# Folding the modulation row strips: two PE transposes and a Vector reduction in place of the fold matmul

A Trainium2 kernel in raw Bass, reviewed for correctness before it was run.

## The reference

~~~python
import jax, jax.numpy as jnp
from jax import lax
import numpy as np
D_MODEL = 1024
BATCH = 1
SEQ = 128
DEPTH = 2
DEC_BATCH = 1
DEC_SEQ = 256
PAST_LEN = 128
GRID_W = 64
N_HEADS_A = 8
N_KV_A = 2
HD_A = 64
Q_BLOCK = 128
ROPE_THETA = 10000.0
N_HEADS_B = 4
DK_B = 64
DV_B = 128
GK_RANK = 16
GK_NORMALIZER = 16.0
GLA_CHUNK = 64
N_HEADS_C = 8
HD_C = 64
W_LORA = 64
A_LORA = 64
G_LORA = 128
GN_EPS = 64e-5
NORM_EPS = 1e-6
WIDTH_A = N_HEADS_A * HD_A
KV_A = N_KV_A * HD_A
WIDTH_BK = N_HEADS_B * DK_B
WIDTH_BV = N_HEADS_B * DV_B
WIDTH_C = N_HEADS_C * HD_C
N_BRANCH = 3
D_FF = ((8 * D_MODEL + 3 * 256 - 1) // (3 * 256)) * 256
OFF_QA = 0
OFF_KA = OFF_QA + WIDTH_A
OFF_VA = OFF_KA + KV_A
OFF_QB = OFF_VA + KV_A
OFF_KB = OFF_QB + WIDTH_BK
OFF_VB = OFF_KB + WIDTH_BK
OFF_GB = OFF_VB + WIDTH_BV
OFF_GKF = OFF_GB + WIDTH_BV
OFF_GKB = OFF_GKF + GK_RANK
OFF_C = OFF_GKB + GK_RANK
C_COLS = 3 * WIDTH_C + 2 * W_LORA + 2 * A_LORA + G_LORA
OFF_GATE = OFF_C + C_COLS
N_IN = OFF_GATE + N_BRANCH * D_MODEL
C_R = 0
C_K = C_R + WIDTH_C
C_V = C_K + WIDTH_C
C_WF = C_V + WIDTH_C
C_WB = C_WF + W_LORA
C_AF = C_WB + W_LORA
C_AB = C_AF + A_LORA
C_G = C_AB + A_LORA
kernel_name = 'hybrid_diffusion_prefix_gqa_gla_rwkv7_step'
def rms_norm(x, g, eps=NORM_EPS):
    xf = x.astype(jnp.float32)
    y = xf * lax.rsqrt(jnp.mean(xf * xf, axis=-1, keepdims=True) + eps)
    return (y * g.astype(jnp.float32)).astype(x.dtype)
def flip_t(a):
    return jnp.flip(a, axis=1)
def axial_rope(x):
    T = x.shape[1]
    rows = T // GRID_W
    t = jnp.arange(rows * GRID_W)
    row = (t // GRID_W).astype(jnp.float32)
    col = (t % GRID_W).astype(jnp.float32)
    n_pairs = HD_A // 4
    inv = ROPE_THETA ** (-jnp.arange(n_pairs, dtype=jnp.float32) / n_pairs)
    ang = jnp.concatenate([row[:, None] * inv, col[:, None] * inv], axis=-1)
    cos = jnp.cos(ang)[None, :, None, :]
    sin = jnp.sin(ang)[None, :, None, :]
    xp = x.astype(jnp.float32).reshape(x.shape[:-1] + (HD_A // 2, 2))
    x0, x1 = xp[..., 0], xp[..., 1]
    out = jnp.stack([x0 * cos - x1 * sin, x0 * sin + x1 * cos], axis=-1)
    return out.reshape(x.shape).astype(x.dtype)
def block_attention(q, k, v):
    B, Tq, H, hd = q.shape
    G = H // N_KV_A
    nb = Tq // Q_BLOCK
    qb = q.reshape(B, nb, Q_BLOCK, N_KV_A, G, hd).transpose(1, 0, 2, 3, 4, 5)
    scale = hd ** -0.5
    def one_block(qblk):
        s = jnp.einsum('bqkgd,bskd->bkgqs', qblk, k, preferred_element_type=jnp.float32) * scale
        p = jax.nn.softmax(s, axis=-1)
        return jnp.einsum('bkgqs,bskd->bqkgd', p.astype(v.dtype), v)
    o = lax.map(one_block, qb)
    return o.transpose(1, 0, 2, 3, 4, 5).reshape(B, Tq, H * hd)
def gla_chunked(q, k, v, log_a, s0):
    B, T, H, dk = q.shape
    dv = v.shape[-1]
    n = T // GLA_CHUNK
    def chunks(a):
        return a.astype(jnp.float32).reshape(B, n, GLA_CHUNK, H, a.shape[-1]).transpose(1, 0, 3, 2, 4)
    causal = jnp.tril(jnp.ones((GLA_CHUNK, GLA_CHUNK), dtype=bool))[:, :, None]
    def step(s, inp):
        qc, kc, vc, gc = inp
        b = jnp.cumsum(gc, axis=2)
        o_inter = jnp.einsum('bhcd,bhde->bhce', qc * jnp.exp(b), s)
        rel = jnp.where(causal, b[:, :, :, None, :] - b[:, :, None, :, :], -jnp.inf)
        att = jnp.sum(qc[:, :, :, None, :] * kc[:, :, None, :, :] * jnp.exp(rel), axis=-1)
        o_intra = jnp.einsum('bhij,bhje->bhie', att, vc)
        b_last = b[:, :, -1:, :]
        s_new = jnp.exp(b_last[:, :, 0, :])[..., None] * s + jnp.einsum('bhcd,bhce->bhde', kc * jnp.exp(b_last - b), vc)
        return s_new, o_inter + o_intra
    s_fin, o = lax.scan(step, s0.astype(jnp.float32), (chunks(q), chunks(k), chunks(v), chunks(log_a)))
    return o.transpose(1, 0, 3, 2, 4).reshape(B, T, H, dv), s_fin
def rwkv7_scan(r, decay, k, v, a_vec, b_vec, s0):
    def step(s, inp):
        rt, wt, kt, vt, at, bt = inp
        sa = jnp.einsum('bhij,bhj->bhi', s, at)
        s = s * wt[:, :, None, :] + sa[..., None] * bt[:, :, None, :] + vt[..., None] * kt[:, :, None, :]
        return s, jnp.einsum('bhij,bhj->bhi', s, rt)
    seq = tuple(z.astype(jnp.float32).transpose(1, 0, 2, 3) for z in (r, decay, k, v, a_vec, b_vec))
    s_fin, y = lax.scan(step, s0.astype(jnp.float32), seq)
    return y.transpose(1, 0, 2, 3), s_fin
def centred_shift(u, mu):
    prev = jnp.pad(u[:, :-1], ((0, 0), (1, 0), (0, 0)))
    nxt = jnp.pad(u[:, 1:], ((0, 0), (0, 1), (0, 0)))
    return u + mu * (0.5 * (prev + nxt) - u)
def trunk_layer(x, cond, lp, ctx):
    (w_ada, b_ada, g_mix, g_ffn, w_in, q_gain, k_gain, gk_w2, gk_b, gla_gain,
     mu_c, w0, w2, a0, a2, g2, k_k, k_a, r_k, lnx_w, lnx_b,
     w_po_a, w_po_b, w_po_c, w_out, w_ffn_in, w_ffn_out) = lp
    B, T, _ = x.shape
    latent = ctx is not None
    mod = (jax.nn.silu(cond) @ w_ada + b_ada)[:, None, :]
    sh1, sc1, gt1, sh2, sc2, gt2 = jnp.split(mod, 6, axis=-1)
    h = rms_norm(x, g_mix) * (1 + sc1) + sh1
    p = h @ w_in
    qa = rms_norm(p[..., OFF_QA:OFF_KA].reshape(B, T, N_HEADS_A, HD_A), q_gain)
    ka = rms_norm(p[..., OFF_KA:OFF_VA].reshape(B, T, N_KV_A, HD_A), k_gain)
    va = p[..., OFF_VA:OFF_QB].reshape(B, T, N_KV_A, HD_A)
    if latent:
        keys = jnp.concatenate([ctx[0].astype(x.dtype), axial_rope(ka)], axis=1)
        vals = jnp.concatenate([ctx[1].astype(x.dtype), va], axis=1)
        o_a = block_attention(axial_rope(qa), keys, vals)
    else:
        o_a = block_attention(qa, ka, va)
    qb = p[..., OFF_QB:OFF_KB].reshape(B, T, N_HEADS_B, DK_B) * (DK_B ** -0.5)
    kb = p[..., OFF_KB:OFF_VB].reshape(B, T, N_HEADS_B, DK_B)
    vb = p[..., OFF_VB:OFF_GB].reshape(B, T, N_HEADS_B, DV_B)
    gb = p[..., OFF_GB:OFF_GKF]
    def log_decay(lr, d):
        z = (lr @ gk_w2[d] + gk_b[d]).astype(jnp.float32)
        return (jax.nn.log_sigmoid(z) / GK_NORMALIZER).reshape(B, T, N_HEADS_B, DK_B)
    lg_f = log_decay(p[..., OFF_GKF:OFF_GKB], 0)
    lg_b = log_decay(p[..., OFF_GKB:OFF_C], 1)
    if latent:
        sg_f0, sg_b0 = ctx[2][:, 0], ctx[2][:, 1]
    else:
        sg_f0 = jnp.zeros((B, N_HEADS_B, DK_B, DV_B), jnp.float32)
        sg_b0 = sg_f0
    ob_f, sg_f = gla_chunked(qb, kb, vb, lg_f, sg_f0)
    ob_b, sg_b = gla_chunked(flip_t(qb), flip_t(kb), flip_t(vb), flip_t(lg_b), sg_b0)
    o_b = (ob_f + flip_t(ob_b)).astype(x.dtype)
    o_b = rms_norm(o_b, gla_gain).reshape(B, T, WIDTH_BV) * jax.nn.silu(gb)
    pc = centred_shift(p[..., OFF_C:OFF_GATE], mu_c)
    heads = lambda z: z.reshape(B, T, N_HEADS_C, HD_C)
    r = heads(pc[..., C_R:C_K]).astype(jnp.float32)
    kc = pc[..., C_K:C_V]
    vc = heads(pc[..., C_V:C_WF]).astype(jnp.float32)
    kkf = heads(kc * k_k).astype(jnp.float32)
    kk = kkf * lax.rsqrt(jnp.sum(kkf * kkf, axis=-1, keepdims=True) + 1e-12)
    def dir_terms(d, wlr, alr):
        wl = (w0[d] + jnp.tanh(wlr) @ w2[d]).astype(jnp.float32)
        decay = jnp.exp(-jnp.exp(-jax.nn.softplus(-wl) - 0.5))
        a = jax.nn.sigmoid((a0[d] + alr @ a2[d]).astype(jnp.float32))
        kd = kc.astype(jnp.float32) * (1 + (a - 1) * k_a.astype(jnp.float32))
        return heads(decay), heads(a), heads(kd)
    dec_f, a_f, kd_f = dir_terms(0, pc[..., C_WF:C_WB], pc[..., C_AF:C_AB])
    dec_b, a_b, kd_b = dir_terms(1, pc[..., C_WB:C_AF], pc[..., C_AB:C_G])
    if latent:
        sr_f0, sr_b0 = ctx[3][:, 0], ctx[3][:, 1]
    else:
        sr_f0 = jnp.zeros((B, N_HEADS_C, HD_C, HD_C), jnp.float32)
        sr_b0 = sr_f0
    y_f, sr_f = rwkv7_scan(r, dec_f, kd_f, vc, -kk, kk * a_f, sr_f0)
    y_b, sr_b = rwkv7_scan(flip_t(r), flip_t(dec_b), flip_t(kd_b), flip_t(vc),
                           flip_t(-kk), flip_t(kk * a_b), sr_b0)
    y = y_f + flip_t(y_b)
    mean = jnp.mean(y, axis=-1, keepdims=True)
    var = jnp.var(y, axis=-1, keepdims=True)
    gn = ((y - mean) * lax.rsqrt(var + GN_EPS)).reshape(B, T, WIDTH_C) * lnx_w + lnx_b
    rkf = r_k.astype(jnp.float32)
    bonus = (jnp.sum(r * kd_f * rkf, axis=-1, keepdims=True) + jnp.sum(r * kd_b * rkf, axis=-1, keepdims=True)) * vc
    g_c = jax.nn.sigmoid(pc[..., C_G:]) @ g2
    o_c = ((gn + bonus.reshape(B, T, WIDTH_C)) * g_c).astype(x.dtype)
    gates = jax.nn.sigmoid(p[..., OFF_GATE:].astype(jnp.float32)).astype(x.dtype).reshape(B, T, N_BRANCH, D_MODEL)
    merged = (gates[..., 0, :] * (o_a @ w_po_a) + gates[..., 1, :] * (o_b @ w_po_b)
              + gates[..., 2, :] * (o_c @ w_po_c))
    x = x + gt1 * (merged @ w_out)
    h2 = rms_norm(x, g_ffn) * (1 + sc2) + sh2
    gu = h2 @ w_ffn_in
    x = x + gt2 * ((jax.nn.silu(gu[..., :D_FF]) * gu[..., D_FF:]) @ w_ffn_out)
    if latent:
        return x, None
    return x, (ka, va, jnp.stack([sg_f, sg_b], axis=1), jnp.stack([sr_f, sr_b], axis=1))
def setup_inputs(seed: int = 0) -> dict:
    key = jax.random.key(seed)
    ks = iter(jax.random.split(key, 40))
    L = DEPTH
    D = D_MODEL
    def nrm(shape, scale=1.0):
        return jax.random.normal(next(ks), shape, jnp.float32) * scale
    def uni(shape, lo, hi):
        return jax.random.uniform(next(ks), shape, jnp.float32, lo, hi)
    return {
        'x_prompt': nrm((BATCH, SEQ, D)),
        'x_sample': nrm((DEC_BATCH, DEC_SEQ, D)),
        'cache_k': nrm((DEC_BATCH, L, PAST_LEN, N_KV_A, HD_A)),
        'cache_v': nrm((DEC_BATCH, L, PAST_LEN, N_KV_A, HD_A)),
        'state_gla': nrm((DEC_BATCH, L, 2, N_HEADS_B, DK_B, DV_B), 0.5),
        'state_rwkv': nrm((DEC_BATCH, L, 2, N_HEADS_C, HD_C, HD_C), 0.5),
        'c': nrm((DEC_BATCH, D)),
        'c_ctx': nrm((D,)),
        'w_ada': nrm((L, D, 6 * D), 0.5 * D ** -0.5),
        'b_ada': nrm((L, 6 * D), 0.02),
        'g_mix': 1.0 + nrm((L, D), 0.02),
        'g_ffn': 1.0 + nrm((L, D), 0.02),
        'w_in': nrm((L, D, N_IN), D ** -0.5),
        'q_gain': 1.0 + nrm((L, HD_A), 0.02),
        'k_gain': 1.0 + nrm((L, HD_A), 0.02),
        'gk_w2': nrm((L, 2, GK_RANK, WIDTH_BK), GK_RANK ** -0.5),
        'gk_b': nrm((L, 2, WIDTH_BK), 0.1),
        'gla_gain': 1.0 + nrm((L, DV_B), 0.02),
        'mu_c': uni((L, C_COLS), 0.0, 1.0),
        'w0': uni((L, 2, WIDTH_C), -5.0, -1.0),
        'w2': nrm((L, 2, W_LORA, WIDTH_C), 0.1 * W_LORA ** -0.5),
        'a0': nrm((L, 2, WIDTH_C), 0.1),
        'a2': nrm((L, 2, A_LORA, WIDTH_C), 0.1 * A_LORA ** -0.5),
        'g2': nrm((L, G_LORA, WIDTH_C), G_LORA ** -0.5),
        'k_k': 0.85 + nrm((L, WIDTH_C), 0.02),
        'k_a': 1.0 + nrm((L, WIDTH_C), 0.02),
        'r_k': nrm((L, N_HEADS_C, HD_C), 0.1),
        'lnx_w': 1.0 + nrm((L, WIDTH_C), 0.02),
        'lnx_b': nrm((L, WIDTH_C), 0.02),
        'w_po_a': nrm((L, WIDTH_A, D), WIDTH_A ** -0.5),
        'w_po_b': nrm((L, WIDTH_BV, D), WIDTH_BV ** -0.5),
        'w_po_c': nrm((L, WIDTH_C, D), WIDTH_C ** -0.5),
        'w_out': nrm((L, D, D), D ** -0.5),
        'w_ffn_in': nrm((L, D, 2 * D_FF), D ** -0.5),
        'w_ffn_out': nrm((L, D_FF, D), D_FF ** -0.5),
    }
def reference(x_prompt, x_sample, cache_k, cache_v, state_gla, state_rwkv, c, c_ctx,
              w_ada, b_ada, g_mix, g_ffn, w_in, q_gain, k_gain, gk_w2, gk_b, gla_gain,
              mu_c, w0, w2, a0, a2, g2, k_k, k_a, r_k, lnx_w, lnx_b,
              w_po_a, w_po_b, w_po_c, w_out, w_ffn_in, w_ffn_out):
    y_prompt = x_prompt
    y_sample = x_sample
    cond_ctx = c_ctx[None, :]
    ks, vs, sgs, srs = [], [], [], []
    for li in range(DEPTH):
        lp = (w_ada[li], b_ada[li], g_mix[li], g_ffn[li], w_in[li], q_gain[li], k_gain[li],
              gk_w2[li], gk_b[li], gla_gain[li], mu_c[li], w0[li], w2[li], a0[li], a2[li], g2[li],
              k_k[li], k_a[li], r_k[li], lnx_w[li], lnx_b[li], w_po_a[li], w_po_b[li], w_po_c[li],
              w_out[li], w_ffn_in[li], w_ffn_out[li])
        y_prompt, (k_l, v_l, sg_l, sr_l) = trunk_layer(y_prompt, cond_ctx, lp, None)
        ks.append(k_l)
        vs.append(v_l)
        sgs.append(sg_l)
        srs.append(sr_l)
        y_sample, _ = trunk_layer(y_sample, c, lp,
                                  (cache_k[:, li], cache_v[:, li], state_gla[:, li], state_rwkv[:, li]))
    new_cache_k = jnp.stack(ks, axis=1)
    new_cache_v = jnp.stack(vs, axis=1)
    new_state_gla = jnp.stack(sgs, axis=1)
    new_state_rwkv = jnp.stack(srs, axis=1)
    return (y_prompt, y_sample, new_cache_k, new_cache_v, new_state_gla, new_state_rwkv)
_drawn_inputs = setup_inputs
def setup_inputs(seed=0):
    import zlib
    import numpy as np
    out = dict(_drawn_inputs(seed))
    spreads = {}
    factors = {'cache_k': 6.226,
     'cache_v': 4.905,
     'state_gla': 8.0,
     'state_rwkv': 4.083,
     'g_ffn': 7.173,
     'q_gain': 8.0,
     'k_gain': 2.859,
     'gla_gain': 24.194,
     'w2': 5.657,
     'lnx_w': 30.641,
     'lnx_b': 31.377}
    for name, (base, spread) in spreads.items():
        noise = np.random.default_rng([zlib.crc32(name.encode()), seed]).standard_normal(out[name].shape)
        drawn = base * np.exp(spread * noise) if base else spread * noise
        out[name] = __import__('jax').numpy.asarray(drawn.astype(out[name].dtype))
    for name, factor in factors.items():
        out[name] = (out[name] * factor).astype(out[name].dtype)
    return out
~~~

## The kernel before

This version passed the check below.

Parts that the change does not touch are left out, as marked.

~~~python
import concourse.bass as bass
from concourse import mybir
from contextlib import ExitStack
import numpy as np
D = 1024
KD = D // 128
C = 3
CH = 128
T = C * CH
L = 2
NH_A, HD = 8, 64
DFF = 2816
NF = DFF // 128
OFF_GK, OFF_C, OFF_GATE = 2304, 2336, 4256
LEVELS = 7
SCALE = HD ** -0.5
C0 = float(np.exp(-0.5))
ROPE_THETA, GRID_W = 10000.0, 64
_COLS = [("ident", 128), ("ones", 128), ("blocks", 128), ("eps", 4), ("fold", 2), ("dup", 256), ("duprot", 256), ("rot", 128),
         ("cos", 256), ("sin", 256), ("upper", LEVELS * 128), ("lower", LEVELS * 128),
         ("seen", 2 * 128), ("later", 4), ("eye", 64), ("odd", 1), ("odd16", 1), ("own16", 4), ("scan", T), ("scan64", T)]
COL, _at = {}, 0
# ... lines 23 to 25 left out
NCONST = _at
_ROWS = [("g_mix", 8), ("g_ffn", 8), ("mu", 15), ("w0", 8), ("a0", 8), ("k_k", 4), ("k_a", 4), ("r_k", 4),
# ... lines 28 to 32 left out
def constants():
# ... lines 34 to 38 left out
    put("ones", 1.0)
    put("fold", p[:, None] % 32 == np.arange(2)[None, :])
    put("blocks", (p[:, None] // 64 == p[None, :] // 64))
    dup, duprot = np.zeros((128, 2, 128)), np.zeros((128, 2, 128))
# ... lines 43 to 64 left out
    put("upper", upper.transpose(1, 0, 2).reshape(128, -1))
    put("lower", upper.transpose(2, 0, 1).reshape(128, -1))
    row, col = p[:, None] % 64, np.arange(64)[None, :]
    put("seen", np.concatenate([row < col, row <= col, row > col, row >= col], axis=1))
    put("later", p[:, None] // 16 % 4 < np.arange(4)[None, :])
    put("eye", p[:, None] % 64 == np.arange(64)[None, :])
    put("odd", (p // 32 % 2)[:, None])
    put("odd16", (p // 16 % 2)[:, None])
    put("own16", p[:, None] // 16 % 4 == np.arange(4)[None, :])
    put("scan", (np.arange(T) % CH != 0)[None, :])
    put("scan64", (np.arange(T) % 64 != 0)[None, :])
    put("eps", np.array([1e-6, 1e-12, 64e-5, 0.0])[None, :])
    return m
def step_kernel(nc, x_prompt, x_sample, cache_k, cache_v, state_gla, state_rwkv, c, c_ctx,
                w_ada, b_ada, g_mix, g_ffn, w_in, q_gain, k_gain, gk_w2, gk_b, gla_gain,
                mu_c, w0, w2, a0, a2, g2, k_k, k_a, r_k, lnx_w, lnx_b,
                w_po_a, w_po_b, w_po_c, w_out, w_ffn_in, w_ffn_out, const,
                y_prompt, y_sample, new_k, new_v, new_gla, new_rwkv, layers=L):
    fp32, fp32r, u32 = mybir.dt.float32, mybir.dt.float32r, mybir.dt.uint32
    ALU, ACT, AX = mybir.AluOpType, mybir.ActivationFunctionType, mybir.AxisListType
    mult, add, sub, amax, amin = ALU.mult, ALU.add, ALU.subtract, ALU.max, ALU.min
    with ExitStack() as ctx:
        offset = {}
        def sb(name, shape):
            offset[name] = nc.sbuf_base
            return ctx.enter_context(nc.sbuf_tensor(name, shape, fp32))
        def sb_rounded(name, shape):
            return nc.alloc_sbuf_tensor_at(name + "_rounded", shape, fp32r, offset=offset[name])
        def sem(name):
            return ctx.enter_context(nc.semaphore(name))
        x = sb("x", [128, KD, T])
        h = sb("h", [128, KD, T])
        mg = sb("mg", [128, KD, T])
        gate = sb("gate", [128, KD, T])
        NSLOT, SLOT = 3, 2048
        ring = sb("ring", [128, NSLOT, SLOT])
        arena = sb("arena", [128, 34, T])
        pa, pb, pc = arena[:, 0:6, :], arena[:, 6:19, :], arena[:, 19:34, :]
        ff = arena[:, 0:NF, :]
        NSCR = 31 * T + 768 + 640
        scr = sb("scr", [128, NSCR])
        cst = sb("cst", [128, NCONST])
        par = sb("par", [128, L, 128])
        mod = sb("mod", [128, L, 48, 2])
        modrow = sb("modrow", [128, 2, 256])
        gtmp = sb("gtmp", [128, 2, T])
        sc1 = sb("sc1", [128, KD, 2])
        sc2 = sb("sc2", [128, KD, 2])
        scond = sb("scond", [128, 2, KD])
        mus = sb("mus", [128, 2, 15])
        oka = sb("oka", [128, 4])
        lora = sb("lora", [128, 4, 512])
        small = sb("small", [128, 96])
        banks = [ctx.enter_context(nc.psum_tensor(f"bank{i}", [128, 512], fp32)) for i in range(8)]
        def K(name):
            return cst[:, COL[name][0]:COL[name][1]]
        ident, ones, blocks = K("ident"), K("ones"), K("blocks")
        eps = K("eps")
        upper = K("upper").rearrange("p (k q) -> p k q", k=LEVELS)
        lower = K("lower").rearrange("p (k q) -> p k q", k=LEVELS)
        seen = K("seen").rearrange("p (d q) -> p d q", d=2)
        upper64 = seen[:, 0, 0:64]
        RELOAD = slice(COL["dup"][0], COL["lower"][1])
        def P(l, name, i=0):
            return par[:, l, ROW[name] + i:ROW[name] + i + 1]
        def over(ap, n):
            return ap.unsqueeze(1).to_broadcast([ap.shape[0], n, ap.shape[1]])
        scr_r, mg_r = sb_rounded("scr", [128, NSCR]), sb_rounded("mg", [128, KD, T])
        gate_r, arena_r = sb_rounded("gate", [128, KD, T]), sb_rounded("arena", [128, 34, T])
        def area(start, scratch=scr):
            at = [start]
            def take(n, *dims):
                a = scratch[:, at[0]:at[0] + n]
                at[0] += n
                assert at[0] <= NSCR, at[0]
                if len(dims) == 2:
                    return a.rearrange("p (a b) -> p a b", a=dims[0])
                if len(dims) == 3:
                    return a.rearrange("p (a b c) -> p a b c", a=dims[0], b=dims[1])
                return a
            return take
        flat_mg = mg[:, :, :].rearrange("p a b -> p (a b)")
        shp = [flat_mg[:, 390 * i:390 * i + 390].rearrange("p (a b) -> p a b", a=3) for i in range(2)]
        shs = [mg[:, 3 + i, :].rearrange("p (a b) -> p a b", a=3) for i in range(2)]
        take = area(0, scr_r)
        h_hi, h_lo = take(KD * T, KD, T), take(KD * T, KD, T)
        whi = [take(SLOT), gate_r[:, :, :].rearrange("p a b -> p (a b)")[:, T:T + SLOT]]
        wlo = [take(SLOT), take(SLOT)]
        mg_hi, mg_lo = arena_r[:, 0:8, :], mg_r
        src_hi, src_lo = arena_r[:, 14:18, :], arena_r[:, 19:23, :]
        squared = [scr[:, 0:KD * T].rearrange("p (a b) -> p a b", a=KD), arena[:, 23:31, :]]
# ... lines 156 to 184 left out
        BT = [[take(768, 6, 2, 64) for _ in range(2)] for _ in range(2)]
        ZZ = take(768, 2, 6, 64)
        HS = take(768, 2, 6, 64)
# ... lines 188 to 191 left out
        ZO = Zb[:, 1152:1536].rearrange("p (c q) -> p c q", c=6)
# ... lines 193 to 196 left out
        AT, RV = take(768, 2, 6, 64), take(768, 2, 6, 64)
# ... lines 198 to 205 left out
        BK = pb[:, 8:12, :].rearrange("p (d h) (c q) -> p d h c q", d=2, c=6)
        Q = pa[:, 0:4, :].rearrange("p (d h) (c q) -> p d h c q", d=2, c=6)
# ... lines 208 to 210 left out
        W = reuse[:, 512:1024].rearrange("p (j a i) -> p j a i", j=16, a=2)
# ... lines 212 to 232 left out
        S = {n: sem(n) for n in (
# ... lines 234 to 240 left out
        PER = {}
# ... lines 242 to 284 left out
        NROWS = 17
        NPHASE = 5
# ... lines 287 to 291 left out
        FILLS = (4, 4, 0, 2, 2, 2, 2, 1, 1, 1, 1, 2, 2, 2, 1, 1, 2, 2, 2, 1, 1, 1, 2, 1, 1, 1, 2, 1, 1)
# ... lines 293 to 385 left out
        NPAIR = len(blocks_a) // 2
# ... lines 387 to 399 left out
        def _(pe):
# ... lines 401 to 419 left out
            def fill_used(l, name, j):
                last_use[order.index((l, name, j))] = fill_ready, len(fills)
            def turn(out, in_, rows=None):
                rows = rows or slice(0, in_.shape[0])
                return pe.transpose(out, in_, ident[rows, rows])
# ... lines 425 to 427 left out
            b = item("A", "cond")
            turn(b[:, 0:16], crow[0:16, :]).then_inc(psum_ready, 1)
            def parameters(l):
                pe.wait_ge(S["zeroed"], told("zeroed", 0, 1))
                pe.wait_ge(rows_in[l], 16 * NROWS)
                pe.wait_ge(*room())
                b = item("V", "par", l)
                turn(b[:, 0:128], prow[:, l, :]).then_inc(psum_ready, 1)
            parameters(0)
            def norm_sum(l, which):
# ... lines 438 to 440 left out
                    if k % 2 == 0:
                        pe.wait_ge(S["squares"], told("squares", l, 4 * which + k // 2 + 1))
                    ins = pe.matmul(b[:, 0:T], ones, squared[which][:, k, :], start=k == 0, stop=k == KD - 1)
                ins.then_inc(psum_ready, 1)
            def split(l, name, j):
                m = splits.index((l, name, j))
                return shaped(whi[m % 2], name, j), shaped(wlo[m % 2], name, j), m + 1
            def products(outs, right, ready=None):
                nk = len(right[0])
                for k in range(nk):
                    if ready:
                        name, *at = ready
                        pe.wait_ge(S[name + "_hi"], told(name + "_hi", at[0], at[1] + k + 1))
                    for o, w_hi, w_lo in outs:
                        pe.matmul(o, w_hi[:, k, :], right[0][k], start=k == 0, stop=False)
                        pe.matmul(o, w_lo[:, k, :], right[0][k], start=False, stop=False)
                    if ready:
                        pe.wait_ge(S[name + "_lo"], told(name + "_lo", at[0], at[1] + k + 1))
                    for o, w_hi, w_lo in outs:
                        ins = pe.matmul(o, w_hi[:, k, :], right[1][k], start=False, stop=k == nk - 1)
                        if k == nk - 1:
                            ins.then_inc(psum_ready, 1)
            def proj(l, chunk, tags, right, ready=None, width=128):
                w_hi, w_lo, count = split(l, *chunk)
                pe.wait_ge(S["w_lo"], count)
                outs = []
                for i, (key, tag) in enumerate(tags):
                    pe.wait_ge(*room())
                    b = item(key, *tag)
                    cols = slice(128 * i, 128 * i + width)
                    outs.append((b[0:width, 0:T], w_hi[:, :, cols], w_lo[:, :, cols]))
                    if not ready:
                        products(outs, right)
                        outs = []
                if ready:
                    products(outs, right, ready)
                used(l, *chunk)
            def tiles(ap, n):
                return [ap[:, k, :] for k in range(n)]
            h_parts = tiles(h_hi, KD), tiles(h_lo, KD)
            def turn_mod(l, j):
                pe.wait_ge(*emptied("ada", l, j))
                pe.wait_ge(*fill_room())
                b = fill_item("V", "modT", l, j)
                for i in range(2):
                    ins = pe.matmul(b[:, 2 * i:2 * i + 2], modrow[:, j % 2, 128 * i:128 * i + 128], K("fold"), start=True, stop=True)
                ins.then_inc(fill_ready, 1)
                finished.append(("modT", l, j))
            def side_steps(plan):
                rows = []
                for n, work in enumerate(plan):
                    kind, l, j = work[0], work[1], work[-1]
                    last_of_chunk = all(chunk(later) != chunk(work) for later in plan[n + 1:])
                    pe.wait_ge(*arrived(*chunk(work)))
                    w = weights(*chunk(work))
                    pe.wait_ge(*fill_room())
                    b = fill_item("V" if kind == "po" else "A", *work)
                    if kind == "ada":
                        for k in range(KD):
                            strip = 32 * (k % 4)
                            ins = pe.matmul(b[strip:strip + 2, 0:256], scond[:, :, k], w[:, k, :], start=k < 4, stop=k >= 4)
                    elif kind == "gate":
                        for k in range(KD):
                            ins = pe.matmul(b[:, 0:T], w[:, k, 128 * (j % 2):128 * (j % 2) + 128], h[:, k, :], start=k == 0, stop=k == KD - 1)
                            if k % 2 and k < KD - 1:
                                yield
                    else:
                        src = (pa[:, 0:4, :], pb[:, 4:8, :])[work[2]]
                        for k in range(4):
                            ins = pe.matmul(b[:, 0:T], w[:, k, 128 * (j % 4):128 * (j % 4) + 128], src[:, k, :], start=k == 0, stop=k == 3)
                            if k == 1:
                                yield
                    ins.then_inc(fill_ready, 1)
                    finished.append(work)
                    if last_of_chunk:
                        fill_used(*chunk(work))
                    if kind == "ada":
                        rows.append(work[1:])
                    while len(rows) > 2:
                        turn_mod(*rows.pop(0))
                    yield
                while rows:
                    turn_mod(*rows.pop(0))
            side = [iter(())]
            def fill(n):
                for _ in range(n):
                    next(side[0], None)
            def finish(l, k):
                for _ in side[0]:
                    pass
                finished.append(("phase", l, k))
# ... lines 532 to 536 left out
            for k in range(KD):
                pe.wait_ge(*room())
                b = item("AV"[k % 2], "xT", k)
                for cc in range(C):
                    ins = turn(b[:, CH * cc:CH * cc + CH], mg[:, :, :].rearrange("p a b -> p (a b)")[:, D * cc + 128 * k:D * cc + 128 * k + 128])
                ins.then_inc(psum_ready, 1)
            parameters(1)
            fill(2)
            for l in range(layers):
# ... lines 546 to 561 left out
                for i in range(5):
                    pe.wait_ge(*room())
                    b = item("A", "qkms", l, i)
                    pe.matmul(b[:, 0:T], blocks, mg[:, i, :], start=True, stop=True).then_inc(psum_ready, 1)
                pe.wait_ge(*room())
                b = item("A", "vT", l)
                for cc in range(C):
                    ins = turn(b[:, CH * cc:CH * cc + CH], pa[:, 5, CH * cc:CH * cc + CH])
                ins.then_inc(psum_ready, 1)
                pe.wait_ge(kv_in, 48 * (l + 1))
                pe.wait_ge(*room())
                b = item("A", "kcT", l)
                for g in range(2):
                    ins = turn(b[:, 128 * g:128 * g + 128], kcs[:, g, :])
                ins.then_inc(psum_ready, 1)
                for i in range(4):
                    pe.wait_ge(S["att_normed"], told("att_normed", l, i + 1))
                    pe.wait_ge(*room())
                    b = item("V", "rot", l, i)
                    pe.matmul(b[:, 0:256], K("rot"), pa[:, i, CH:T], start=True, stop=True).then_inc(psum_ready, 1)
                pe.wait_ge(S["att_normed"], told("att_normed", l, 5))
                pe.wait_ge(*room())
                b = item("A", "kT", l)
                turn(b[:, 0:128], pa[:, 4, 0:CH]).then_inc(psum_ready, 1)
                for g in range(2):
                    pe.wait_ge(*room())
                    b = item("V", "kdup", l, g)
                    pe.matmul(b[:, 0:T], K("dup")[:, 128 * g:128 * g + 128], pa[:, 4, :], start=True, stop=True).then_inc(psum_ready, 1)
                    pe.wait_ge(*room())
                    b = item("V", "kdrot", l, g)
                    pe.matmul(b[:, 0:256], K("duprot")[:, 128 * g:128 * g + 128], pa[:, 4, CH:T], start=True, stop=True).then_inc(psum_ready, 1)
                fill(3)
                pe.wait_ge(S["att_keys"], told("att_keys", l, 1))
# ... lines 595 to 609 left out
                for pair in range(NPAIR + 3):
                    if pair < NPAIR:
                        for idx in (2 * pair, 2 * pair + 1):
# ... lines 613 to 617 left out
                            ks = kd[r, g, 0:128] if qc == 0 else kd[r, g, 128:512]
                            pe.matmul(b[:, 0:n], pa[r, hd // 2, CH * qc:CH * qc + CH], ks, start=True, stop=True).then_inc(psum_ready, 1)
                    fill(3 if pair % 3 == 0 else 2)
                    if pair >= 5 and (pair - 5) % 3 == 0:
                        heads_out((pair - 5) // 3)
                    if 1 <= pair <= NPAIR:
                        for idx in (2 * pair - 2, 2 * pair - 1):
# ... lines 625 to 628 left out
                            for j in range(1 if qc == 0 else 3):
                                ins = turn(b[:, 128 * j:128 * j + 128], prob[idx % 4][:, 128 * j:128 * j + 128])
                            ins.then_inc(psum_ready, 1)
                finish(l, 1)
# ... lines 633 to 635 left out
                for d in range(2):
                    for hp in range(2):
                        pe.wait_ge(*room())
                        b = item("A", "z", l, 2 * d + hp)
                        pe.matmul(b[:, 0:T], lora[0:32, 0, 256 * d + 128 * hp:256 * d + 128 * hp + 128],
                                       pb[0:32, 12, :], start=True, stop=True).then_inc(psum_ready, 1)
                for hp in range(2):
                    pair = []
# ... lines 644 to 646 left out
                    for cc in range(C):
                        cs = slice(CH * cc, CH * cc + CH)
                        for r, b in zip(hr, pair):
                            ins = pe.matmul(b[:, cs], pb[r, 2 + hp, cs], pb[r, hp, cs], start=True, stop=True)
                            if cc == C - 1:
                                ins.then_inc(psum_ready, 1)
                fill(4)
                for hp in range(4):
                    pe.wait_ge(S["rw_kksq"], told("rw_kksq", l, hp + 1))
                    pe.wait_ge(*room())
                    b = item("A", "kkms", l, hp)
                    pe.matmul(b[:, 0:T], blocks, kkn[hp], start=True, stop=True).then_inc(psum_ready, 1)
                for cc in range(C):
                    pe.wait_ge(*room())
                    b = item("A", "vbT", l, cc)
                    for i in range(4):
                        ins = turn(b[:, 128 * i:128 * i + 128], pb[:, 4 + i, CH * cc:CH * cc + CH])
                    ins.then_inc(psum_ready, 1)
                fill(6)
                pe.wait_ge(S["gla_scaled"], told("gla_scaled", l, 1))
                for m, (cc, d) in enumerate(combos):
                    pe.wait_ge(*room())
                    b = item("A", "khT", l, m)
                    for hp in range(2):
                        ins = turn(b[:, 128 * hp:128 * hp + 128], ke[:, 2 * d + hp, CH * cc:CH * cc + CH])
                    ins.then_inc(psum_ready, 1)
                pe.wait_ge(gla_in, 16 * (l + 1))
                for m, (cc, d) in enumerate(combos):
# ... lines 675 to 678 left out
                    for hp in range(2):
                        for half in range(2):
                            hh = 2 * hp + half
                            ins = pe.matmul(b[hr[half], 128 * hp:128 * hp + 128], kht[:, m, 64 * hh:64 * hh + 64],
                                            vbt[:, cc, 128 * hh:128 * hh + 128], start=True, stop=True)
                    ins.then_inc(psum_ready, 1)
                for n in range(2 * LEVELS):
                    fill(1)
                    pe.wait_ge(S["gla_z"], told("gla_z", l, n + 1))
                    for hp in range(2):
# ... lines 689 to 692 left out
                        for cc in range(C):
                            for r, b in zip(hr, pair):
                                zc = zl[n % 2][r, hp, CH * cc:CH * cc + CH]
                                ins = pe.matmul(b[:, CH * cc:CH * cc + CH], zc, zc, start=True, stop=True)
                                if cc == C - 1:
                                    ins.then_inc(psum_ready, 1)
# ... lines 699 to 717 left out
                for hh in range(4):
                    pe.wait_ge(S["gla_osq"], told("gla_osq", l, hh + 1))
                    pe.wait_ge(*room())
                    b = item("A", "obms", l, hh)
                    pe.matmul(b[:, 0:T], ones, lg[:, hh, :], start=True, stop=True).then_inc(psum_ready, 1)
                def loras(g):
                    hp, d = groups[g]
                    for name, w, src in (("wl", 1, 12), ("al", 2, 13)):
                        pe.wait_ge(*room())
                        b = item("A", name, l, g)
                        pe.matmul(b[:, 0:T], lora[hr[d], w, 128 * hp:128 * hp + 128], pc[hr[d], src, :], start=True, stop=True).then_inc(psum_ready, 1)
                pe.wait_ge(S["rw_lora"], told("rw_lora", l, 1))
                loras(0)
# ... lines 731 to 897 left out
                def gated(hp):
                    pe.wait_ge(S["rw_terms"], told("rw_terms", l, 8))
                    pe.wait_ge(*room())
                    b = item("A", "gc", l, hp)
                    pe.matmul(b[:, 0:T], lora[:, 3, 128 * hp:128 * hp + 128], pc[:, 14, :], start=True, stop=True).then_inc(psum_ready, 1)
                def bonus(hp):
                    pe.wait_ge(S["rw_bonus"], told("rw_bonus", l, hp + 1))
                    pe.wait_ge(*room())
                    b = item("V", "bonus", l, hp)
                    pe.matmul(b[:, 0:T], blocks, pc[:, 4 + hp, :], start=True, stop=True).then_inc(psum_ready, 1)
                def head_mean(hp):
                    pe.wait_ge(*emptied("Y", l, hp))
                    pe.wait_ge(*room())
                    b = item("V", "gnm", l, hp)
                    pe.matmul(b[:, 0:T], blocks, pc[:, hp, :], start=True, stop=True).then_inc(psum_ready, 1)
                def head_var(hp):
                    pe.wait_ge(S["rw_ysq"], told("rw_ysq", l, hp + 1))
                    pe.wait_ge(*room())
                    b = item("A", "gnv", l, hp)
                    pe.matmul(b[:, 0:T], blocks, sq[hp], start=True, stop=True).then_inc(psum_ready, 1)
                steps = iter(FILLS)
                fill(next(steps))
# ... lines 920 to 1139 left out
        def _(act):
            step, tells, empties, last, before = counting("A")
            A = act.activation
            told_ada = []
            def side_work(*tag):
                for t in before(*tag):
                    if t[0] == "ada":
# ... lines 1147 to 1150 left out
                        act.wait_ge(fill_ready, filled(*t))
                        A(modrow[:, j % 2, :], bank(*t)[:, 0:256], ACT.Copy).then_inc(*empties(*t))
                        continue
                    kind, l, br, j = t
# ... lines 1155 to 1189 left out
            def rstd(l, which):
# ... lines 1191 to 1193 left out
                b = bank("ms", l, which)
                A(gate[:, 0, :], b[:, 0:T], ACT.Ln, bias=eps[:, 0:1], scale=1.0 / D).then_inc(*empties("ms", l, which))
                act.wait_ge(*last())
                A(gate[:, 0, :], gate[:, 0, :], ACT.Exp, scale=-0.5).then_inc(*tells("rstd"))
# ... lines 1198 to 1211 left out
            for l in range(layers):
# ... lines 1213 to 1239 left out
                for n in range(15):
# ... lines 1241 to 1252 left out
                    if n < KD:
                        act.wait_ge(S["h_lo"], told("h_lo", l, n + 1))
                        for cols, i in ((slice(0, CH), 0), (slice(CH, T), 1)):
                            A(h[:, n, cols], h[:, n, cols], ACT.Identity, bias=mod[:, l, n, i:i + 1]).then_inc(*step())
                side_work("phase", l, 0)
                barrier(act, "act", l, 0)
# ... lines 1259 to 1261 left out
                for i in range(5):
                    side_work("qkms", l, i)
                    act.wait_ge(psum_ready, filled("qkms", l, i))
                    b = bank("qkms", l, i)
                    A(gate[:, i, :], b[:, 0:T], ACT.Ln, bias=eps[:, 0:1], scale=1.0 / HD).then_inc(*empties("qkms", l, i))
                act.wait_ge(*last())
                for i in range(5):
# ... lines 1269 to 1304 left out
                for n in range(4):
                    side_work("z", l, n)
                    act.wait_ge(psum_ready, filled("z", l, n))
                    b = bank("z", l, n)
                    A(zz[:, n, :], b[:, 0:T], ACT.Identity, bias=P(l, "gk_b", n)).then_inc(*empties("z", l, n))
                act.wait_ge(S["gla_abs"], told("gla_abs", l, 1))
                A(lg, lg, ACT.Exp, scale=-1.0).then_inc(*step())
                act.wait_ge(*last())
                A(lg, lg, ACT.Ln, bias=1.0).then_inc(*tells("gla_log"))
                for hp in range(4):
                    A(kkn[hp], pc[:, 4 + hp, :], ACT.Square, scale=P(l, "k_k", hp)).then_inc(*tells("rw_kksq"))
                for hp in range(4):
                    side_work("kkms", l, hp)
                    act.wait_ge(psum_ready, filled("kkms", l, hp))
                    b = bank("kkms", l, hp)
                    A(kkn[hp], b[:, 0:T], ACT.Ln, bias=eps[:, 1:2], scale=1.0).then_inc(*empties("kkms", l, hp))
                for cc in range(C):
                    side_work("vbT", l, cc)
# ... lines 1323 to 1327 left out
                act.wait_ge(*last())
                A(pc[:, 14, :], pc[:, 14, :], ACT.Copy, bias=0.5, scale=0.5).then_inc(*tells("rw_lora"))
                act.wait_ge(S["gla_beta"], told("gla_beta", l, 1))
                A(edT, tot, ACT.Exp, scale=1.0 / 16).then_inc(*step())
# ... lines 1332 to 1350 left out
                for hh in range(4):
                    side_work("obms", l, hh)
                    act.wait_ge(psum_ready, filled("obms", l, hh))
                    b = bank("obms", l, hh)
                    A(zz[:, hh, :], b[:, 0:T], ACT.Ln, bias=eps[:, 0:1], scale=1.0 / 128).then_inc(*empties("obms", l, hh))
                act.wait_ge(*last())
                for hh in range(4):
# ... lines 1358 to 1360 left out
                def decays(g):
# ... lines 1362 to 1366 left out
                    b = bank("wl", l, g)
                    A(sg, b[:, 0:T], ACT.Tanh, bias=P(l, "w0", 4 * d + hp), scale=0.5).then_inc(*step())
                    act.wait_ge(*last())
                    A(sg, sg, ACT.Copy, bias=0.5, scale=0.5).then_inc(*empties("wl", l, g))
                    side_work("al", l, g)
                    act.wait_ge(psum_ready, filled("al", l, g))
                    b = bank("al", l, g)
                    A(aa, b[:, 0:T], ACT.Tanh, bias=P(l, "a0", 4 * d + hp), scale=0.5).then_inc(*empties("al", l, g))
                def exps(g):
                    hp, d = groups[g]
# ... lines 1377 to 1453 left out
                def head_scales(hps):
# ... lines 1455 to 1457 left out
                    for hp in hps:
                        side_work("gnv", l, hp)
                        act.wait_ge(psum_ready, filled("gnv", l, hp))
                        b = bank("gnv", l, hp)
                        A(sq[hp], b[:, 0:T], ACT.Ln, bias=eps[:, 2:3], scale=1.0 / HD).then_inc(*empties("gnv", l, hp))
                    act.wait_ge(*last())
                    for hp in hps:
# ... lines 1465 to 1516 left out
                squares(l, 1, [0])
                split(first_split + 7)
                squares(l, 1, [1])
                split(first_split + 8)
                squares(l, 1, [2, 3])
                split(first_split + 9)
                rstd(l, 1)
                split_h(l, 2)
                for j in range(NF + 1):
                    if j < NF:
                        side_work("ffi", l, j, 0)
                        act.wait_ge(psum_ready, filled("ffi", l, j, 0))
                        b = bank("ffi", l, j, 0)
                        A(ff[:, j, :], b[:, 0:T], ACT.Silu).then_inc(*empties("ffi", l, j, 0))
                    if j:
                        act.wait_ge(*emptied("ffi", l, j - 1, 1))
                        A(ff_hi[j - 1], ff[:, j - 1, :], ACT.Copy).then_inc(*tells("ff_hi"))
                    if j < NF:
                        split(first_split + 8 + j + 2)
                for j in range(2, 16):
                    split(first_split + 8 + NF + j)
                    if l + 1 < layers and j in (5, 9, 13):
                        squares(l + 1, 0, [j // 4 - 1])
                if l + 1 < layers:
                    following = splits.index((l + 1, "in", 0))
                    split(following)
                    squares(l + 1, 0, [3])
                    split(following + 1)
                barrier(act, "act", l, 4)
            for cc in range(C):
                side_work("yT", cc, 0)
                act.wait_ge(psum_ready, filled("yT", cc, 0))
                b = bank("yT", cc, 0)
                A(h[:, :, :].rearrange("p a b -> p (a b)")[:, D * cc:D * cc + 512], b[:, 0:512], ACT.Copy).then_inc(*empties("yT", cc, 0))
        @block.vector
        def _(dve):
            step, tells, empties, last, before = counting("V")
            tt, ts, stt, cp = dve.tensor_tensor, dve.tensor_scalar, dve.scalar_tensor_tensor, dve.tensor_copy
            def side_work(*tag):
                for t in before(*tag):
                    l, j = t[1], t[-1]
                    dve.wait_ge(fill_ready, filled(*t))
                    b = bank(*t)
                    if t[0] == "modT":
                        bias = par[:, l, ROW["b_ada"] + 2 * j:ROW["b_ada"] + 2 * j + 2].unsqueeze(2).to_broadcast([128, 2, 2])
                        tt(mod[:, l, 2 * j:2 * j + 2, :], b[:, 0:4].rearrange("p (a b) -> p a b", a=2), bias, add).then_inc(*empties(*t))
                        continue
                    dve.wait_ge(*emptied("gate", *t[1:]))
                    if t[2] == 0:
                        stt(out=mg[:, j, :], in0=mg[:, j, :], scalar=1.0, in1=b[:, 0:T], op0=add, op1=mult).then_inc(*empties(*t))
                    else:
                        stt(out=gtmp[:, j % 2, :], in0=gtmp[:, j % 2, :], scalar=1.0, in1=b[:, 0:T], op0=add, op1=mult).then_inc(*empties(*t))
                        dve.wait_ge(*last())
                        tt(mg[:, j, :], mg[:, j, :], gtmp[:, j % 2, :], add).then_inc(*tells("branch_merged"))
            def split(m):
                l, name, j = splits[m]
                dve.wait_ge(S["w_hi"], m + 1)
                tt(shaped(wlo[m % 2], name, j), weights(l, name, j), value(shaped(whi[m % 2], name, j)), sub).then_inc(*tells("w_lo"))
            def split_h(l, which, k):
                dve.wait_ge(S["h_hi"], told("h_hi", l, 8 * which + k + 1))
                if which != 1:
                    shift = 0 if which == 0 else 24
                    for cols, n in ((slice(0, CH), 0), (slice(CH, T), 1)):
                        ins = stt(out=h_lo[:, k, cols], in0=h[:, k, cols], scalar=mod[:, l, shift + k, n:n + 1],
                                  in1=value(h_hi[:, k, cols]), op0=add, op1=sub)
                        ins.then_inc(*(tells("h_lo") if n else step()))
                    return
                tt(h_lo[:, k, :], h[:, k, :], value(h_hi[:, k, :]), sub).then_inc(*tells("h_lo"))
            def c3(ap):
                return ap.rearrange("p (c q) -> p c q", c=C)
            def scales(l, which):
                sc, shift = ((sc1, 0), (sc2, 24))[which]
                gain = ("g_mix", "g_ffn")[which]
                dve.wait_ge(*last())
                g = par[:, l, ROW[gain]:ROW[gain] + 8].unsqueeze(2).to_broadcast([128, 8, 2])
                stt(out=sc[:, :, :], in0=mod[:, l, shift + 8:shift + 16, :], scalar=1.0, in1=g, op0=add, op1=mult).then_inc(*step())
                dve.wait_ge(*last())
            def scaled_rows(which, k):
                sc = (sc1, sc2)[which]
                dve.wait_ge(*last())
                for cols, n in ((slice(0, CH), 0), (slice(CH, T), 1)):
                    ts(h[:, k, cols], x[:, k, cols], sc[:, k, n:n + 1], None, mult).then_inc(*step())
            def norm(l, which):
                dve.wait_ge(*last())
                dve.wait_ge(S["rstd"], told("rstd", l, which + 1))
                for k in range(KD):
                    tt(h[:, k, :], h[:, k, :], gate[:, 0, :], mult).then_inc(*tells("normed"))
                    if k:
                        split_h(l, 2 * which, k - 1)
                split_h(l, 2 * which, KD - 1)
            def residual(l, k, tag, g):
                side_work(*tag)
                dve.wait_ge(psum_ready, filled(*tag))
                b = bank(*tag)
                stt(out=x[:, k, 0:CH], in0=b[:, 0:CH], scalar=mod[:, l, g + k, 0:1], in1=x[:, k, 0:CH], op0=mult, op1=add).then_inc(*step())
                stt(out=x[:, k, CH:T], in0=b[:, CH:T], scalar=mod[:, l, g + k, 1:2], in1=x[:, k, CH:T], op0=mult, op1=add).then_inc(*empties(*tag))
            dve.memset(banks[6][:, :], 0.0).then_inc(*step())
            dve.memset(banks[7][:, :], 0.0).then_inc(*tells("strips_clear"))
# ... lines 1615 to 1629 left out
            for l in range(layers):
# ... lines 1631 to 1704 left out
                for pair in range(NPAIR + 3):
                    if pair < NPAIR:
                        for idx in (2 * pair, 2 * pair + 1):
# ... lines 1708 to 1711 left out
                            b = bank("score", l, idx)
                            dve.tensor_reduce(mx[:, s], b[:, 0:n], AX.X, amax).then_inc(*step())
                            dve.wait_ge(*last())
                            ts(nb[:, s], mx[:, s], -SCALE, None, mult).then_inc(*tells("att_max"))
# ... lines 1716 to 2106 left out
_INS = ['x_prompt', 'x_sample', 'cache_k', 'cache_v', 'state_gla', 'state_rwkv', 'c', 'c_ctx',
# ... lines 2108 to 2110 left out
_OUTS = [(1, 128, 1024), (1, 256, 1024), (1, 2, 128, 2, 64), (1, 2, 128, 2, 64), (1, 2, 2, 4, 64, 128), (1, 2, 2, 8, 64, 64)]
def kernel(**inputs):
# ... lines 2113 to 2118 left out
    for name in _INS:
        a = _np.ascontiguousarray(inputs[name])
        arrays[f"in_{name}_dram"] = a
        args.append(nc.dram_tensor(f"in_{name}_dram", a.shape, _mybir.dt.from_np(a.dtype), kind="ExternalInput").ap())
    arrays["in_const_dram"] = constants()
    args.append(nc.dram_tensor("in_const_dram", (128, NCONST), _mybir.dt.float32, kind="ExternalInput").ap())
    for i, shape in enumerate(_OUTS):
        args.append(nc.dram_tensor(f"out_{i}_dram", shape, _mybir.dt.float32, kind="ExternalOutput").ap())
# ... lines 2127 to 2130 left out
~~~

## The change

The adaLN modulation rows come off the PE as four partial sums, on partitions 0–1, 32–33, 64–65 and 96–97 of `modrow`. They must be added together and turned into columns of `mod`. This version transposes both 128-column halves exactly into one fill bank. The Vector engine then sums the four strips into the small buffer `modsum` and adds the `b_ada` bias from there, so the fp32 matmul against the `fold` constant is no longer needed. The PSUM bank is handed back as soon as the reduction has read it.

~~~diff
--- before.py
+++ after.py
@@ -106,8 +106,9 @@
         cst = sb("cst", [128, NCONST])
         par = sb("par", [128, L, 128])
         mod = sb("mod", [128, L, 48, 2])
         modrow = sb("modrow", [128, 2, 256])
+        modsum = sb("modsum", [128, 2, 2])
         gtmp = sb("gtmp", [128, 2, T])
         sc1 = sb("sc1", [128, KD, 2])
         sc2 = sb("sc2", [128, KD, 2])
         scond = sb("scond", [128, 2, KD])
@@ -482,9 +483,9 @@
                 pe.wait_ge(*emptied("ada", l, j))
                 pe.wait_ge(*fill_room())
                 b = fill_item("V", "modT", l, j)
                 for i in range(2):
-                    ins = pe.matmul(b[:, 2 * i:2 * i + 2], modrow[:, j % 2, 128 * i:128 * i + 128], K("fold"), start=True, stop=True)
+                    ins = turn(b[:, 128 * i:128 * i + 128], modrow[:, j % 2, 128 * i:128 * i + 128])
                 ins.then_inc(fill_ready, 1)
                 finished.append(("modT", l, j))
             def side_steps(plan):
                 rows = []
@@ -1558,9 +1559,12 @@
                     dve.wait_ge(fill_ready, filled(*t))
                     b = bank(*t)
                     if t[0] == "modT":
                         bias = par[:, l, ROW["b_ada"] + 2 * j:ROW["b_ada"] + 2 * j + 2].unsqueeze(2).to_broadcast([128, 2, 2])
-                        tt(mod[:, l, 2 * j:2 * j + 2, :], b[:, 0:4].rearrange("p (a b) -> p a b", a=2), bias, add).then_inc(*empties(*t))
+                        strips = b[:, 0:256].rearrange("p (a s c) -> p a c s", a=2, s=4)[:, :, 0:2, :]
+                        dve.tensor_reduce(modsum[:, :, :], strips, AX.X, add).then_inc(*empties(*t))
+                        dve.wait_ge(*last())
+                        tt(mod[:, l, 2 * j:2 * j + 2, :], modsum[:, :, :], bias, add).then_inc(*step())
                         continue
                     dve.wait_ge(*emptied("gate", *t[1:]))
                     if t[2] == 0:
                         stt(out=mg[:, j, :], in0=mg[:, j, :], scalar=1.0, in1=b[:, 0:T], op0=add, op1=mult).then_inc(*empties(*t))
~~~

## The check

The check is the build for the chip, then a run in the instruction-level simulator with its race detector on. The run must end, and the outputs must be finite and agree with the reference within bounds. The ways it can end:

A. it passes
B. a data race: two accesses to the same memory (SBUF, PSUM or DRAM) that nothing orders, a PSUM bank conflict among them
C. a semaphore race: a wait that different increments can meet, or an increment or clear that is not ordered with a wait and can change what the wait sees
D. deadlock or hang: instructions wait on each other for ever, whether the build finds the cycle, the simulator stops, or the run times out
E. NaN or inf turns up in an output or on the way
F. wrong values: finite, but they differ from the reference by more than the check allows
G. a read of memory that was never written or still holds another tile's data, or an access out of bounds
H. the build refuses the kernel: no space, an operand or instruction that the hardware rules do not allow, or a check of the builder such as low-precision accumulation
I. the chip stops the program with an error

## The review, before the run

**Index arithmetic.** The old matmul gave out[m, c] = the sum over p with p % 32 == c of `modrow[p, 128*i + m]`, at column 2i + c. Now `turn(b[:, 128 * i:128 * i + 128], ...)` puts `modrow[p, 128*i + m]` at row m, column 128i + p. The view `"p (a s c) -> p a c s"` with a=2, s=4 makes c=32, with steps 128 (a), 1 (c) and 32 (s). `[:, :, 0:2, :]` keeps c = 0 and 1. `AX.X` sums the four s values, so the result is [128, 2, 2] in the order (half, condition). That matches `mod[:, l, 2*j:2*j+2, :]` and the bias view. Safe.

**Stale rows.** An `ada` item writes only two rows per strip, yet the ACT copies all 128 rows of `b[:, 0:256]`. The other rows hold the `memset` zeros or old bank data. The fold matrix used to multiply them by zero. Now they land in transposed columns 2–31 of each group of 32, which the slice never reads. The transposes only move these values about, so they stay finite. Each of the 256 columns in the bank is written before the reduction. Safe.

**Bank and written-bits.** Two transposes fill 256 of the bank's 512 fp32 columns. The kernel already packs several transposes per bank, for example in `vbT`. A later `ada` begins each quadrant with `start=k < 4`, so bits left by the transposes do not matter. Safe.

**Releasing the bank.** `empties(*t)` now sits on `tensor_reduce`, the only reader of the bank. The following `tt` reads SBUF only. There is still one `empties` per `modT` item, so the counts behind `fill_room()` hold. Two transposes share one `fill_ready` increment, carried by the second, and the PE completes in order. `modrow` is still read by the PE before that increment. Safe.

**Visibility of `mod`.** The write now carries `step()`, so the release of the bank no longer proves that `mod` is written. In the visible code the readers do not depend on that release.
- `scales` opens with `dve.wait_ge(*last())`.
- The ACT bias reads in the visible phase-0 loop follow `h_lo`, an increment of a later Vector instruction.
- - `residual` reads `mod` on the Vector engine itself, but only behind the phase barriers that follow the writes.
- Letting a later increment vouch for an earlier instruction is already the practice: `split_h` uses `tells("h_lo") if n else step()`.

A hidden ACT wait on `emptied("modT", ...)` would break this, but none is shown.

**`modsum`.** It has one copy. The read after the reduction is guarded by `dve.wait_ge(*last())`, the same pattern as the `gtmp` path. The next `modT` overwrites `modsum` after the previous `tt` has read it, with only Vector program order between them. When `while rows: turn_mod(...)` emits two in a row, `fill_room()` does not reach that `tt` either. This is a write after a read on one in-order engine. The stale case that the Trainium skill's VectorE page records is a read after a write. This is the place that deserves the least trust, because a detector that demands a semaphore here would report it.

**Space.** Summing the visible allocations per partition:
- `x`, `h`, `mg` and `gate` take 49,152 bytes, `ring` 24,576, `arena` 52,224 and `scr` 53,248.
- `cst` takes 17,728 bytes (4,432 columns).
- The rest takes 15,816 bytes, for a total of 212,744.

The Trainium skill's SBUF page leaves about 208 KiB usable, which is 212,992 bytes. `modsum` needs 16 bytes, or 32 if padded. It fits, though with little to spare. Hidden reservations are the remaining risk.

**Operands and numerics.** The reduction has three free dimensions, fp32 in and out, and a single PSUM input. The `tt` has two SBUF inputs, both starting at partition 0. The transpose is fp32 to fp32 through `ident`, as elsewhere. Summing four fp32 values is no less accurate than the matmul.

**Deadlock.** No new cross-engine wait is added. The Vector engine waits only on its own completed reduction.

Chances: A 71%, B 14%, C 1%, D 2%, E 1%, F 3%, G 1%, H 6%, I 1%.

Forecast: A

## The result

The version failed with a data race.

~~~text
RaceCondition: Single-core race (core 0)
WRITE(modsum) without proper synchronization with prior op READ(modsum) which is DVE instruction #15, but this WRITE is only synchronized with DVE instructions through #14.
Prior Instruction I-17287 : DVE TensorTensor wait:S[dve_emptied_fill]>=1 out=[dt.float32@mod_set:[[192, 128], [1, 4]]] in=[dt.float32@modsum_set:[[4, 128], [1, 4]], dt.float32@par_set+74:[[256, 128], [1, 2], [0, 2]]] op=AluOpType.add  update:S[dve_steps]++1
Current Instruction I-17289 : DVE TensorReduce wait:S[fill_ready]>=6 out=[dt.float32@modsum_set:[[4, 128], [1, 4]]] in=[dt.float32@bank7_set:[[512, 128], [128, 2], [1, 2], [32, 4]]] op=AluOpType.add axis=AxisListType.X  update:S[dve_emptied_fill]++1
~~~

## The repair

A later version passed the same check. Against the failing version:

~~~diff
--- before.py
+++ after.py
@@ -101,19 +101,19 @@
         arena = sb("arena", [128, 34, T])
         pa, pb, pc = arena[:, 0:6, :], arena[:, 6:19, :], arena[:, 19:34, :]
         ff = arena[:, 0:NF, :]
         NSCR = 31 * T + 768 + 640
         scr = sb("scr", [128, NSCR])
         cst = sb("cst", [128, NCONST])
         par = sb("par", [128, L, 128])
         mod = sb("mod", [128, L, 48, 2])
         modrow = sb("modrow", [128, 2, 256])
-        modsum = sb("modsum", [128, 2, 2])
+        modsum = sb("modsum", [128, 2, 2, 2])
         gtmp = sb("gtmp", [128, 2, T])
         sc1 = sb("sc1", [128, KD, 2])
         sc2 = sb("sc2", [128, KD, 2])
         scond = sb("scond", [128, 2, KD])
         mus = sb("mus", [128, 2, 15])
         oka = sb("oka", [128, 4])
         lora = sb("lora", [128, 4, 512])
         small = sb("small", [128, 96])
         banks = [ctx.enter_context(nc.psum_tensor(f"bank{i}", [128, 512], fp32)) for i in range(8)]
@@ -1555,21 +1555,21 @@
             tt, ts, stt, cp = dve.tensor_tensor, dve.tensor_scalar, dve.scalar_tensor_tensor, dve.tensor_copy
             def side_work(*tag):
                 for t in before(*tag):
                     l, j = t[1], t[-1]
                     dve.wait_ge(fill_ready, filled(*t))
                     b = bank(*t)
                     if t[0] == "modT":
                         bias = par[:, l, ROW["b_ada"] + 2 * j:ROW["b_ada"] + 2 * j + 2].unsqueeze(2).to_broadcast([128, 2, 2])
                         strips = b[:, 0:256].rearrange("p (a s c) -> p a c s", a=2, s=4)[:, :, 0:2, :]
-                        dve.tensor_reduce(modsum[:, :, :], strips, AX.X, add).then_inc(*empties(*t))
+                        dve.tensor_reduce(modsum[:, j % 2, :, :], strips, AX.X, add).then_inc(*empties(*t))
                         dve.wait_ge(*last())
-                        tt(mod[:, l, 2 * j:2 * j + 2, :], modsum[:, :, :], bias, add).then_inc(*step())
+                        tt(mod[:, l, 2 * j:2 * j + 2, :], modsum[:, j % 2, :, :], bias, add).then_inc(*step())
                         continue
                     dve.wait_ge(*emptied("gate", *t[1:]))
                     if t[2] == 0:
                         stt(out=mg[:, j, :], in0=mg[:, j, :], scalar=1.0, in1=b[:, 0:T], op0=add, op1=mult).then_inc(*empties(*t))
                     else:
                         stt(out=gtmp[:, j % 2, :], in0=gtmp[:, j % 2, :], scalar=1.0, in1=b[:, 0:T], op0=add, op1=mult).then_inc(*empties(*t))
                         dve.wait_ge(*last())
                         tt(mg[:, j, :], mg[:, j, :], gtmp[:, j % 2, :], add).then_inc(*tells("branch_merged"))
             def split(m):
~~~

## Which parts matter

Each of these was run through the same check:

- only the part of the repair at lines 110 to 110 (from `modsum = sb("modsum", [128, 2, 2])`) of the failing version: was refused by the build ("AssertionError: tensor_reduce output free size mismatch: expected 4 elements per partition for axis=X, but output has 8 elements. Input shape: (128, 2, 2, 4), output shape: (128, 2, 2, 2) /   line 2131, in kernel: step_kernel(nc, *args) /   line 1552, in step_kernel: @block.vector")
- only the part of the repair at lines 1564 to 1566 (from `dve.tensor_reduce(modsum[:, :, :], strips, AX.X, add).then_inc(*emptie`) of the failing version: was refused by the build ("IndexError: too many indices for AP: access pattern is 3-dimensional, but 4 were indexed /   line 2131, in kernel: step_kernel(nc, *args) /   line 1552, in step_kernel: @block.vector")

## Why

**The fault.** The change adds one small SBUF buffer with a single copy, `modsum = sb("modsum", [128, 2, 2])`. For each `modT` item the Vector engine uses it twice:

- `dve.tensor_reduce(modsum[:, :, :], strips, AX.X, add).then_inc(*empties(*t))` writes it.
- `tt(mod[:, l, 2 * j:2 * j + 2, :], modsum[:, :, :], bias, add).then_inc(*step())` reads it.

Between the two stands `dve.wait_ge(*last())`, so the read after the write is ordered. Nothing comparable stands between the `tt` of one item and the reduction of the next. The item begins with `dve.wait_ge(fill_ready, filled(*t))`, which waits for the PE. No wait in this loop names the increment that the previous `tt` made through `step()`.

**How the message comes about.** The prior instruction is a `tt` with `wait:S[dve_emptied_fill]>=1`. It waited for the first release of a fill bank by the Vector engine, and it is instruction #15. In code order the reduction stands directly before it, and that reduction made the increment. This fits #14. The `tt` then reads `modsum` and increments `dve_steps`.

The current instruction is the next reduction, with `wait:S[fill_ready]>=6`. The count fits the second `modT` item if the plan opens with `ada` items. Three `ada` items and the first `modT` give four increments, since `while len(rows) > 2` fires at the third row. The next `ada` gives five and the second `modT` gives six.

What that reduction knows of the Vector engine's own work therefore ends at #14. The `dve_steps` increment of #15 has been awaited by nothing that this reduction waits for. The write of `modsum` can thus overlap the read in #15, as far as the detector can prove.

The route through the PE does not help. The bank's release sits on the reduction, so the release of that item which `fill_room()` can wait for reports the reduction's end, not the end of the `tt`.

**The repair.** It makes two copies, `[128, 2, 2, 2]`, and picks one with `j % 2` in both the reduction and the `tt`. Neighbouring items with j of opposite parity then touch different bytes. Two items later the copy is used again. By then the item in between has run its `dve.wait_ge(*last())` on its own reduction. That reduction stands after the first `tt` on the same engine, and the detector counts Vector progress as "through" a number. The first read is then covered. This orders the reuse through a wait, as long as the Vector engine completes its instructions in order, as the detector's count assumes, and neighbouring `modT` items alternate in parity. The plan's order is not shown, but `modrow[:, j % 2, ...]` already uses the same parity index.

**The parts.** Neither half runs alone. The wider allocation by itself leaves an output of 8 elements where 4 are expected. The indices by themselves ask for a fourth dimension that is not there. The runs therefore show only that the halves need each other. No line of the repair is unrelated, and the `strips` view stays as it was.

A `dve.wait_ge(*last())` before the reduction, with a single copy, should also order the pair. Not run.

**Not settled.** What stands between I-17287 and I-17289 is not printed, nor are the bodies of `fill_room`, `filled` and `last`. The naming of #14 and of the second item is a count that fits, not a printed fact.

## On a chip

Harm on a chip is not shown. The stale case measured in the Trainium skill's VectorE page, "VectorE: DVE Perf Modes", is a read after a write with no semaphore between, while this is a write after a read. The same page says that an instruction that is not held can start before the earlier one has drained, so program order alone is no proof of safety; if the write did land before the read, wrong modulation values would follow.

## The review in hindsight

The review found the exact place, called it the one that deserves the least trust, and then forecast A. The step that went wrong is the use made of "This is a write after a read on one in-order engine." The sentence is true, but the review took program order as enough because the skill page's measured case is a read after a write. That a case is not among the measured failures does not show that the detector accepts it.

The review also called the wait after the reduction "the same pattern as the `gtmp` path". That holds for the read after the write, but the path differs in the point that mattered: `gtmp[:, j % 2, :]` has two copies, and so has `modrow[:, j % 2, ...]`. Each is small scratch written anew for successive items, and each alternates. Of the three, `modsum` alone had one copy.

In places the visible Vector code opens with a wait on its own last increment before it overwrites a buffer, as `scaled_rows` does with `dve.wait_ge(*last())` before writing `h`. Listing the semaphores that the second reduction waits for, only `fill_ready`, against the increment of the `tt`, made by `step()`, would have shown the gap. The review did see that `fill_room()` "does not reach that `tt`", which was already the argument for B.

## What to carry to other kernels

When a change adds a scratch buffer that is written and read once per item, check both edges: the read after its write, and the next item's write after that read. In hand-synchronised code the race detector can reject the second edge even when both instructions run on one engine in program order. Follow each increment to a wait: if no wait before the next write covers the last reader, through its own increment or that of a later compute instruction on its engine, and no drain or barrier stands between, order the two with a wait or an explicit drain, or alternate two copies and check that some wait before each reuse covers the earlier read, as in the repair. A bank release that moves to an earlier instruction vouches for nothing after that instruction.
